# A change to a kernel

A Trainium2 kernel in raw Bass. Each change is traced through the code before it is run; then its result is given, and at the end why.

## The inputs

From the reference program:

~~~python
D_MODEL = 2048
BATCH = 1
SEQ = 256
DEPTH = 1
CHUNK = 64
Q_BLOCK = 128
D_MIX = D_MODEL
HGRN_WIDTH = D_MIX // 2
HGRN_DK = 128
HGRN_HEADS = HGRN_WIDTH // HGRN_DK
HGRN_DV = HGRN_WIDTH // HGRN_HEADS
FOX_WIDTH = D_MIX - HGRN_WIDTH
FOX_HEAD_DIM = 128
FOX_HEADS = FOX_WIDTH // FOX_HEAD_DIM
D_FF = ((8 * D_MODEL // 3 + 255) // 256) * 256
CONV_WIDTH = 3
EPS = 1e-6
FOX_GATE_BIAS_OFFSET = 2.0
IN_SIZES = (HGRN_HEADS * HGRN_DK, HGRN_HEADS * HGRN_DK, HGRN_WIDTH, HGRN_WIDTH,
            FOX_WIDTH, FOX_WIDTH, FOX_WIDTH, FOX_HEADS)
D_IN = sum(IN_SIZES)
DEPTH_2 = 2
N_MEM = 256
N_A_LAYERS = DEPTH_2 // 2
N_B_LAYERS = DEPTH_2 - N_A_LAYERS
HEAD_DIM = 128
MIX_WIDTH = D_MODEL
MEM_HEADS = 4
MEM_WIDTH = MEM_HEADS * HEAD_DIM
BRANCH_WIDTH = MIX_WIDTH - MEM_WIDTH
POOL_WINDOWS = (2, 4, 8, 16)
N_POOL_GROUPS = len(POOL_WINDOWS)
POOL_GROUP = BRANCH_WIDTH // N_POOL_GROUPS
MOBA_HEADS = BRANCH_WIDTH // HEAD_DIM
MOBA_BLOCK = 256
MOBA_TOPK = 3
Q_CHUNK = 64
def setup_inputs(seed=0):
    out = dict(first_inputs(seed))
    for name, value in second_inputs(seed + 1).items():
        if name != "x":
            out[name + "_2"] = value
    return out
def setup_inputs(seed=0):
    import zlib
    import numpy as np
    out = dict(_drawn_inputs(seed))
    spreads = {}
    factors = {'norm1_gain': 2.711,
     'hgrn_norm_gain': 6.517,
     'fox_gate_bias': 3.856,
     'norm2_gain': 4.063,
     'ffn_conv_b': 6.037,
     'final_norm_gain': 2.738,
     'mem_2': 3.74,
     'w_mem_kv_2': 3.602,
     'pool_scale_2': 8.0}
    for name, (base, spread) in spreads.items():
        noise = np.random.default_rng([zlib.crc32(name.encode()), seed]).standard_normal(out[name].shape)
        drawn = base * np.exp(spread * noise) if base else spread * noise
        out[name] = __import__('jax').numpy.asarray(drawn.astype(out[name].dtype))
    for name, factor in factors.items():
        out[name] = (out[name] * factor).astype(out[name].dtype)
    return out
~~~

## The kernel

This version passes the check below. Parts that the changes do not touch are left out, as marked.

~~~python
import concourse.bass as bass
from concourse import mybir
from contextlib import ExitStack
F32 = mybir.dt.float32
F32R = mybir.dt.float32r
BF16 = mybir.dt.bfloat16
U32 = mybir.dt.uint32
ALU = mybir.AluOpType
ACT = mybir.ActivationFunctionType
AX = mybir.AxisListType
P = 128
TOK = 256
TT = TOK // P
D = 2048
KT = D // P
HG = 1024
HH = HG // P
# ... lines 18 to 20 left out
FB = DFF // P
# ... lines 22 to 25 left out
PG = 3
WINDOWS = (2, 4, 8, 16)
PAD = 16
EPS = 1e-6
# ... lines 30 to 33 left out
SLOT = 2048
RAWS = 4
# ... lines 36 to 40 left out
        self.source, self.mats, self.form, self.rhs = source, mats, form, rhs
        self.tile0, self.chunk0 = first
        self.end = (self.tile0 + chunks * tpc, self.chunk0 + chunks)
def program(nc, A):
    ctx = ExitStack()
    with ctx:
        def sb(name, shape, dt=F32):
            return ctx.enter_context(nc.sbuf_tensor(name, shape, dt))
        def sem(name):
            return ctx.enter_context(nc.semaphore(name))
        ident = sb("ident", [P, P])
# ... lines 52 to 54 left out
        rowsel = sb("rowsel", [P, 6])
        headsel = sb("headsel", [P, HH])
        plainsel = sb("plainsel", [P, 2])
# ... lines 58 to 60 left out
        colv = sb("colv", [P, 321])
        convp = sb("convp", [P, FB, 4])
        epsr = sb("epsr", [P, 1])
# ... lines 64 to 66 left out
        lb = sb("lb", [P, HH])
        omlb = sb("omlb", [P, HH])
        lbt = sb("lbt", [P, 4, HH])
# ... lines 70 to 74 left out
        ssq = sb("ssq", [P, TT, 4])
        ssum = sb("ssum", [P, TT])
        nrs = sb("nrs", [P, 4, TT])
        nnm = sb("nnm", [P, TT])
# ... lines 79 to 85 stand in the diff
        K = 1024
        def at(name, kib, shape, dt=F32):
            return nc.alloc_sbuf_tensor_at(name, shape, dt, offset=base + int(kib * K))
        raw = at("raw", 0, [P, RAWS, SLOT])
        hl_ring = at("hl_ring", 32, [P, RINGS, 2, SLOT], F32R)
        hi, lo = hl_ring[:, :, 0, :], hl_ring[:, :, 1, :]
        xt = at("xt", 96, [P, TT, D])
        ahl = at("ahl", 112, [P, KT, 2, TOK], F32R)
# ... lines 94 to 100 stand in the diff
        memh, meml = memhl[:, :, 0, :], memhl[:, :, 1, :]
        normx = at("normx", 80, [P, TT, D])
        rowbuf = at("rowbuf", 176, [P, 2, D])
        ytmp = at("ytmp", 192, [P, 2, 512])
# ... lines 105 to 107 left out
        vrows = at("vrows", 192, [P, 3, P])
# ... lines 109 to 112 left out
        fwhi = at("fwhi", 176, [P, KT, P], F32R)
        fwlo = at("fwlo", 184, [P, KT, P], F32R)
# ... lines 115 to 123 left out
        def blocks(t, n=8):
            return t.rearrange("p (b t) -> p b t", t=TOK)
# ... lines 126 to 130 left out
        G = ctx.enter_context(nc.psum_tensor("G", [P, 4, 512], F32))
        SB = ctx.enter_context(nc.psum_tensor("SB", [P, 2, 512], F32))
        TB = ctx.enter_context(nc.psum_tensor("TB", [P, 512], F32))
        OB = ctx.enter_context(nc.psum_tensor("OB", [P, 512], F32))
        XP = [SB[:, 0, :], SB[:, 1, :], TB[:, :], OB[:, :]]
        memop = nc.dram_tensor("memop_scratch", (P, KT * 2 * TOK), F32R, kind="Internal").ap()
        memkv = nc.dram_tensor("memkv_scratch", (2, P, SLOT), F32, kind="Internal").ap()
        raw_loaded = [sem(f"raw_loaded{s}") for s in range(RAWS)]
        hi_ready, lo_ready, tile_used = sem("hi_ready"), sem("lo_ready"), sem("tile_used")
# ... lines 140 to 153 stand in the diff
        mem_saved, mem_back, row_loaded, res_seq = (sem("mem_saved"), sem("mem_back"), sem("row_loaded"), sem("res_seq"))
        fw_loaded, fb_loaded, fw_hi, fw_lo = sem("fw_loaded"), sem("fb_loaded"), sem("fw_hi"), sem("fw_lo")
        fg_done, fg_seq, fg_act, fw_zero = sem("fg_done"), sem("fg_seq"), sem("fg_act"), sem("fw_zero")
        sel_seq, gate_seq, fg_bias = sem("sel_seq"), sem("gate_seq"), sem("fg_bias")
        f_hi, f_lo, g_silu = sem("f_hi"), sem("f_lo"), sem("g_silu")
# ... lines 159 to 161 left out
        r_sq, r_stat, r_ln, r_rstd, r_seq, r_hi, r_lo = (sem("r_sq"), sem("r_stat"), sem("r_ln"), sem("r_rstd"),
                                                  sem("r_seq"), sem("r_hi"), sem("r_lo"))
        conv_c, conv_1, conv_2, conv_s, h_hi, h_lo = (
            sem("conv_c"), sem("conv_1"), sem("conv_2"), sem("conv_s"), sem("h_hi"), sem("h_lo"))
        s_sc, s_mx, s_exp, s_inv, s_p, s_t, s_tc, s_o, s_tmp = (
            sem("s_scores"), sem("s_max"), sem("s_exp"), sem("s_inv"), sem("s_probs"), sem("s_probsT"),
            sem("s_probsT_sb"), sem("s_out"), sem("s_out_sb"))
# ... lines 169 to 181 left out
        def std(w, col):
            v = kview(w)
            def source(c, t):
                return v[:, t * 8:t * 8 + 8, col + c * 256:col + (c + 1) * 256]
            return source
        def ffn_source(half):
            vg, vu = kview(A["w_ffn_gate"]), kview(A["w_ffn_up"])
            def source(c, t):
                n0 = half * HB * P + (c // 2) * 256
                return (vu if c % 2 else vg)[:, t * 8:t * 8 + 8, n0:n0 + 256]
# ... lines 192 to 194 left out
            def source(c, t):
                k = half * HB + 4 * t
                return v[:, k:k + min(4, HB - 4 * t), c * 512:(c + 1) * 512]
# ... lines 198 to 206 left out
            def source(c, t):
                return v[:, 4 * turn[t]:4 * turn[t] + 4, col + c * 512:col + (c + 1) * 512]
# ... lines 209 to 217 left out
        phases, tiles = {}, []
        at_ = [(0, 0)]
        def add(name, chunks, source, rhs, form="A", tpc=2, size=SLOT, mats=std_mats):
            p = phases[name] = Phase(name, chunks, tpc, size, source, mats, form, rhs, at_[0])
            at_[0] = p.end
            tiles.extend((p, c, t) for c in range(chunks) for t in range(tpc))
        def pairs(hl):
            return lambda k: hl[:, k, :, :]
        def mixed(k):
            return ahl[:, k, :, :] if k < HH else fox_span[:, :, k - HH, :]
        def gathered(k):
            if k >= BB:
# ... lines 230 to 236 stand in the diff
        add("in_fk", 4, std(A["w_in"], 5 * HG), act_ops)
        add("in_fq", 4, std(A["w_in"], 4 * HG), act_ops)
# ... lines 239 to 244 stand in the diff
            add(f"down{half}", 4, down_source(half), h_ops, form="F", tpc=6, size=(SLOT,) * 5 + (SLOT // 2,), mats=down_mats)
        add("mem_k1", 2, std(A["w_mem_kv"][1], 0), act_ops)
        add("in0", 4, std(A["w_in_2"][0], 2 * BR), second_ops)
        add("in0_branch", 6, std(A["w_in_2"][0], 0), second_ops)
# ... lines 249 to 258 left out
        order = list(phases.values())
# ... lines 260 to 271 left out
        def split(eng, act, n):
            if n >= len(tiles):
                return
            size, r, s = tile_size(tiles[n][0], tiles[n][2]), n % RAWS, n % RINGS
            if act:
                eng.wait_ge(raw_loaded[r], (n // RAWS + 1) * 16)
                if n >= RINGS:
                    eng.wait_ge(tile_used, n - RINGS + 1)
                eng.activation(hi[:, s, 0:size], raw[:, r, 0:size], ACT.Copy).then_inc(hi_ready, 1)
            else:
                eng.wait_ge(hi_ready, n + 1)
                eng.tensor_tensor(lo[:, s, 0:size], raw[:, r, 0:size], hi[:, s, 0:size].bitcast(F32),
                                  ALU.subtract).then_inc(lo_ready, 1)
        def cut_phase(eng, act, name, evict, between=None):
            p = phases[name]
            for c in range(p.chunks):
                for t in range(p.tpc):
                    m = c * p.tpc + t
                    split(eng, act, p.tile0 + m + 2)
                    if between is not None:
                        between(m)
# ... lines 293 to 299 stand in the diff
                order = [(mats[b], q) for q in range(len(mats[0][1])) for b in (0, 1)]
# ... lines 301 to 306 stand in the diff
                    eng.matmul(G[:, 2 * pair + b, :], hi[:, s, w], p.rhs(k), start=first and q == 0, stop=False)
                for (b, ks, width, col, first, final), q in order[g:g + 2]:
                    kt, k = ks[q]
                    w = slice(kt * width + col, kt * width + col + P)
# ... lines 311 to 317 stand in the diff
                pair = (p.chunk0 + c) % 2
                for t in range(p.tpc):
# ... lines 320 to 328 left out
                    if t == 0 and p.chunk0 + c >= 2:
                        eng.wait_ge(pair_free[pair], (p.chunk0 + c) // 2)
                    if name.startswith("down") and c == 0:
# ... lines 332 to 338 stand in the diff
                            st, sp = first and q == 0, final and q == len(ks) - 1
                            if p.form == "N":
                                w = slice(kt * width + col, kt * width + col + P)
                                out = G[:, 2 * pair + b // 2, b % 2 * TOK:(b % 2 + 1) * TOK]
                                eng.matmul(out, hi[:, s, w], xhl(k)[:, 0, :], start=st, stop=False)
                                eng.matmul(out, hi[:, s, w], xhl(k)[:, 1, :], start=False, stop=False)
                                last = eng.matmul(out, lo[:, s, w], xhl(k)[:, 0, :], start=False, stop=sp)
# ... lines 346 to 388 left out
        def copy_evict(eng, name, block0, blk=ablk):
# ... lines 390 to 401 left out
        def residual_evict(eng, name, alpha=None, ready=None, stats=False):
            p = phases[name]
            def evict(c):
                chunk_wait(eng, p, c)
                if c == 0 and ready is not None:
                    eng.wait_ge(x_res, ready)
                x = xt[:, :, c * 512:(c + 1) * 512]
                g = 2 * pair_of(p, c)
                if alpha is None:
                    left(eng.tensor_tensor(x, x, G[:, g:g + 2, :], ALU.add), p, c)
                else:
                    left(eng.scalar_tensor_tensor(x, x, alpha, G[:, g:g + 2, :], ALU.mult, ALU.add), p, c)
                if stats:
                    left_wait(eng, p, c)
                    for t in range(TT):
                        eng.bn_stats(lnst[:, t, c, :], x[:, t, :]).then_inc(t_bn, 1)
            return evict
# ... lines 419 to 422 left out
        GAINS = (0, 16, 32, 48)
        HIGHER, LOWER = (ah, ah, o2h, o2h), (al, al, o2l, o2l)
        def squares_evict(eng, name):
            p = phases[name]
            def evict(c):
                left_wait(eng, p, c)
                w = slice(c * 512, (c + 1) * 512)
                for t in range(TT):
                    ins = eng.activation(normx[:, t, w], xt[:, t, w], ACT.Square, accum_out=ssq[:, t, c:c + 1])
# ... lines 432 to 440 stand in the diff
            if u < 3:
# ... lines 442 to 448 stand in the diff
                eng.bn_aggr(lnmv[:, t, :], lnst[:, t, :, :].rearrange("p c s -> p (c s)")).then_inc(t_agg, 1)
            eng.wait_ge(t_agg, first + 2)
        def dve_scale(eng, u):
            if u in (1, 2):
                eng.wait_ge(t_sq, 4 * u)
                eng.tensor_reduce(ssum[:, :], ssq[:, :, :], AX.X, ALU.add).then_inc(t_sum, 1)
# ... lines 455 to 461 stand in the diff
            for t in range(TT):
                if u < 3:
                    ins = eng.tensor_scalar(normx[:, t, :], xt[:, t, :], nrs[:, u, t:t + 1], None, ALU.mult)
                else:
# ... lines 466 to 483 stand in the diff
                    eng.wait_ge(t_y, g + 1)
                    eng.activation(HIGHER[u][:, 2 * g:2 * g + 2, :], blocks(ytmp[:, g % 2, :]), ACT.Copy).then_inc(t_hi, 1)
                    continue
                eng.wait_ge(t_t, 8 * u + g + 1)
                for b in range(2):
                    k = 2 * g + b
                    ins = eng.activation(HIGHER[u][:, k, :], XP[g % 4][:, b * 256:(b + 1) * 256], ACT.Identity,
                                         scale=colv[:, GAINS[u] + k:GAINS[u] + k + 1])
                ins.then_inc(t_hi, 1)
        def dve_turn(eng, u, first):
# ... lines 494 to 533 left out
        FR = 6 * HH
# ... lines 535 to 539 left out
        def pe_heads(eng, H, first=0, end=None):
# ... lines 541 to 580 left out
        def act_heads(eng, H, first=0, end=None):
# ... lines 582 to 601 left out
        def dve_heads(eng, H, first=0, end=None):
# ... lines 603 to 663 left out
        state = [T0[:, 1280 + 384 * b:1664 + 384 * b].rearrange("p (a b) -> p a b", a=3) for b in range(2)]
        QD, KE, GS, OUT = rflat[:, 0, :], rflat[:, 1, :], rflat[:, 3, :], rflat[:, 0, :]
# ... lines 666 to 684 stand in the diff
                q, t = i % 4, i // 4
                sp.dma_start(A["result"][t * P:(t + 1) * P, q * 512:(q + 1) * 512], tok_res(q)[:, t, :]).then_inc(out_stored, 16)
            sp.wait_ge(out_stored, 8 * 16)
        @block.gpsimd
        def _(pool):
            count = [0]
            def link(ins):
# ... lines 692 to 704 stand in the diff
                src = v.rearrange("a (r p) -> (a r) p", p=P)
                pool.dma_start(vrows[r0:r0 + n, tile, :], src).then_inc(vec_loaded, 16)
            link(pool.memset(meanw[:, :], 1.0 / D))
# ... lines 708 to 724 left out
            pool.affine_select(out=rowsel[:, :], in_=rowsel[:, :], compare_op=ALU.is_ge, fill=0.0, base=HH - 1,
                               pattern=[[HH, 6]], channel_multiplier=-1).then_inc(sel_seq, 1)
            for j in range(6):
                pool.dma_start(fbias[j * HH:(j + 1) * HH, :], A["fox_bias"].rearrange("a h -> h a")).then_inc(fb_loaded, 16)
            pool.dma_start(fwraw[:, :, :], A["w_in"][:, 7 * HG:7 * HG + HH].rearrange("(t p) n -> p t n", p=P))\
                .then_inc(fw_loaded, 16)
            pool.wait_ge(vec_t, 1)
            pool.memset(fwhi[:, :, :].bitcast(F32), 0.0).then_inc(fw_zero, 1)
            pool.memset(fwlo[:, :, :].bitcast(F32), 0.0).then_inc(fw_zero, 1)
            def store(l, half):
                pool.dma_start(memkv[l][:, half * 1024:(half + 1) * 1024], stage[:, half * 1024:(half + 1) * 1024])\
# ... lines 736 to 749 stand in the diff
            bring_back(ahl)
            pool.wait_ge(tile_used, phases["down1"].end[0])
            pool.dma_start(rowbuf[:, 0, :], A["final"][0:1, :].broadcast_to([P, D])).then_inc(row_loaded, 16)
            phase_over(pool, "mem_k1")
            store(1, 0)
            pool.wait_ge(stored, 32)
            pool.wait_ge(t_lo, 24)
            pool.dma_start(memA, memkv[0]).then_inc(reloaded, 16)
            pool.wait_ge(tile_used, phases["pool"].end[0])
# ... lines 759 to 766 left out
            pool.wait_ge(stored, 64)
            pool.wait_ge(t_lo, 32)
            pool.dma_start(memB, memkv[1]).then_inc(reloaded, 16)
            pool.wait_ge(s_o, 28)
            for v, row in enumerate(("ln_g", "ln_b")):
                pool.dma_start(lnrow[:, v, :], A[row][1:2, :].broadcast_to([P, D])).then_inc(rows_loaded, 16)
            pool.wait_ge(rows_loaded, 32)
# ... lines 774 to 811 stand in the diff
                pe.matmul(TB[:, :], fwhi[:, k, :], ahl[:, k, :, :], start=k == 0, stop=False)
                last = pe.matmul(TB[:, 0:TOK], fwlo[:, k, :], ah[:, k, :], start=False, stop=k == KT - 1)
            last.then_inc(fg_done, 1)
# ... lines 815 to 876 left out
                    pe_heads(pe, fox, 4 + m, 5 + m)
            pe_phase(pe, "in_fk", between=beside_fk)
# ... lines 879 to 892 stand in the diff
                if m == 0:
                    pe.wait_ge(reloaded, 16)
# ... lines 895 to 897 left out
            pe_phase(pe, "in0_branch", between=beside_branch)
# ... lines 899 to 905 stand in the diff
            pe_phase(pe, "in1")
# ... lines 907 to 922 left out
            pe_phase(pe, "in1_q", between=beside_q)
            pe_phase(pe, "in1_gate", between=beside_gate)
            pe_phase(pe, "out1", halves=(((b_lo, 1),), ((b_lo, 2),), ((b_lo, 3),), ((b_lo, 5),)))
# ... lines 926 to 963 stand in the diff
                    act.activation(rflat[:, 1, :], rflat[:, 1, :], ACT.Sigmoid).then_inc(g_sig, 1)
# ... lines 965 to 967 left out
                if m == 5:
                    act.wait_ge(g_seq, 10)
                    act.activation(T0, B, ACT.Exp).then_inc(g_act, 1)
# ... lines 971 to 1021 left out
            def beside_g(m):
# ... lines 1023 to 1029 left out
                if m == 6:
                    silu_g(2)
                    act.wait_ge(s_tmp, HH)
                    act.activation(fox_hi[:, 4:8, :], ablk[:, 36:40, :], ACT.Copy).then_inc(f_hi, 1)
# ... lines 1034 to 1039 left out
            act.wait_ge(tile_used, phases["in_g"].end[0])
            for b in range(4):
                if b == 2:
# ... lines 1043 to 1050 stand in the diff
                def evict(c):
                    i, n = c // 2, c // 2 + b0
                    if c % 2 == 0:
                        act.wait_ge(gate_sum, n + 1)
                        for b in range(2):
                            f = 2 * n + b
                            act.activation(cbuf[:, b, :], gsum[:, b, :], ACT.Identity, scale=convp[:, f, 2:3],
                                           bias=convp[:, f, 3:4]).then_inc(conv_c, 1)
                    else:
                        act.wait_ge(conv_2, n + 1)
                        act.activation(sbuf_[:, :, :], cbuf[:, :, :], ACT.Silu).then_inc(conv_s, 1)
# ... lines 1062 to 1067 stand in the diff
            act_rstd(act, 2)
            cut_phase(act, True, "mem_k1", no_evict, between=turns(2))
            cut_phase(act, True, "in0", no_evict)
# ... lines 1071 to 1149 left out
        def _(dve):
            counts = {}
            def link(sm, ins):
                key = sm.name
                counts[key] = counts.get(key, 0) + 1
                ins.then_inc(sm, 1)
                dve.wait_ge(sm, counts[key])
            def kv_evict(name):
                p = phases[name]
                def evict(c):
                    chunk_wait(dve, p, c)
                    if name == "mem_k1":
                        dve.wait_ge(stored, 16)
# ... lines 1163 to 1217 stand in the diff
                    dve.wait_ge(g_sig, 1)
                    for h in range(HH):
                        f = head(rflat[:, 1, :], h)
                        ins = dve.tensor_scalar(f, f, omlb[:, h:h + 1], lb[:, h:h + 1], ALU.mult, ALU.add)
                    ins.then_inc(g_seq, 1)
# ... lines 1223 to 1229 stand in the diff
                                               ALU.mult, ALU.add).then_inc(g_seq, 1)
            def beside_i(m):
                if m == 0:
                    dve.wait_ge(fg_done, 1)
                    dve.wait_ge(fb_loaded, 96)
                    dve.tensor_scalar(fx, TB[0:FR, 0:TOK], fbias[0:FR, 0:1], None, ALU.add).then_inc(fg_bias, 1)
                    dve.wait_ge(fg_bias, 1)
                    dve.tensor_tensor(fx, fx, TB[0:FR, TOK:2 * TOK], ALU.add).then_inc(fg_seq, 1)
# ... lines 1238 to 1324 left out
            def beside_g(m):
# ... lines 1326 to 1333 left out
                if m == 7:
                    dve.wait_ge(f_hi, 2)
                    dve.tensor_tensor(fox_lo[:, 4:8, :], ablk[:, 36:40, :], fox_hi[:, 4:8, :].bitcast(F32),
                                      ALU.subtract).then_inc(f_lo, 1)
# ... lines 1338 to 1344 left out
            lower(0)
            gated(3)
# ... lines 1347 to 1354 stand in the diff
                b0 = int(name[-1]) * (HB // 2)
                def evict(c):
                    i, n = c // 2, c // 2 + b0
                    if c % 2 == 0:
# ... lines 1359 to 1366 left out
                        for b in range(2):
                            dve.wait_ge(conv_1, n * 2 + (b + 1))
                            ins = dve.scalar_tensor_tensor(cbuf[:, b, 2:TOK], gsum[:, b, 0:TOK - 2],
                                                           convp[:, 2 * n + b, 0:1],
                                                           cbuf[:, b, 2:TOK], ALU.mult, ALU.add)
                        ins.then_inc(conv_2, 1)
                    else:
# ... lines 1374 to 1378 left out
                        dve.wait_ge(up_mul, n + 1)
                        dve.wait_ge(h_hi, n + 1)
# ... lines 1381 to 1386 stand in the diff
            dve_scale(dve, 2)
            cut_phase(dve, False, "mem_k1", kv_evict("mem_k1"), between=turns(2))
# ... lines 1389 to 1569 left out
~~~

## The check

Each version is built for the chip and then run in the instruction-level simulator with its race detector on. The run must end, and the outputs must be finite and agree with the reference within bounds. A version can fail by a data race, a semaphore race, a deadlock, NaN or inf, wrong values, a read of memory that it has not written, or a refusal by the build. The simulator fills memory that was never written with NaN and refuses most reads of bytes that still belong to an earlier tile.

## Change 1, to the kernel above

~~~diff
--- before.py
+++ after.py
@@ -79,7 +79,6 @@
         lnst = sb("lnst", [P, TT, 4, 6])
         lnmv = sb("lnmv", [P, TT, 2])
         lnrs = sb("lnrs", [P, TT])
-        lnnm = sb("lnnm", [P, TT])
         fwraw = sb("fwraw", [P, KT, HH])
         base = (nc.sbuf_base + 31) // 32 * 32
         ctx.enter_context(nc.sbuf_tensor("fence", [P, 200 * 256], F32))
@@ -94,7 +93,6 @@
         ah, al = ahl[:, :, 0, :], ahl[:, :, 1, :]
         scr = at("scr", 112, [P, 4, SLOT])
         arena = at("arena", 144, [P, 7, SLOT])
-        memtok = at("memtok", 112, [P, TT, D])
         ops2 = at("ops2", 144, [P, KT, 2, TOK], F32R)
         o2h, o2l = ops2[:, :, 0, :], ops2[:, :, 1, :]
         memhl = at("memhl", 144, [P, KT, 2, TOK], F32R)
@@ -140,14 +138,16 @@
         pair_free = [sem("pair_free0"), sem("pair_free1")]
         consts, ident_ready = sem("consts"), sem("ident_ready")
         pool_seq = sem("pool_seq")
-        vec_loaded, x_loaded = sem("vec_loaded"), sem("x_loaded")
-        mem_loaded = [sem(f"mem_loaded{q}") for q in range(4)]
+        vec_loaded = sem("vec_loaded")
+        x_loaded = [sem(f"x_loaded{i}") for i in range(3)]
+        mem_loaded, gain_loaded, gain_t, gain_ready = sem("mem_loaded"), sem("gain_loaded"), sem("gain_t"), sem("gain_ready")
         vec_t, vec_ready = sem("vec_t"), sem("vec_ready")
-        in_t, mem_hi, mem_lo, x_ready = sem("in_t"), sem("mem_hi"), sem("mem_lo"), sem("x_ready")
+        in_t, mem_hi, mem_lo = sem("in_t"), sem("mem_hi"), sem("mem_lo")
+        x_square, x_root, x_rstd, x_sum, x_half = sem("x_square"), sem("x_root"), sem("x_rstd"), sem("x_sum"), sem("x_half")
         lb_chain = sem("lb_chain")
         lb_exp = sem("lb_exp")
         stored, reloaded, out_stored = sem("stored"), sem("reloaded"), sem("out_stored")
-        x0_sq, t_sq, t_sum, t_ln, t_rs, t_nm, t_xn = (sem("x0_sq"), sem("t_sq"), sem("t_sum"), sem("t_ln"), sem("t_rs"),
+        t_sq, t_sum, t_ln, t_rs, t_nm, t_xn = (sem("t_sq"), sem("t_sum"), sem("t_ln"), sem("t_rs"),
                                                       sem("t_nm"), sem("t_xn"))
         t_t, t_y, t_hi, t_lo = sem("t_turned"), sem("t_y"), sem("t_hi"), sem("t_lo")
         t_bn, t_agg, x_res = sem("t_bn"), sem("t_agg"), sem("x_res")
@@ -230,7 +230,6 @@
                 return opx[:, k - BB, :, :]
             return opx[:, MH + k, :, :] if k < HH else ops2[:, k, :, :]
         mem_ops, act_ops, h_ops, pool_ops, second_ops = (pairs(memhl), pairs(ahl), pairs(hhl), pairs(phl), pairs(ops2))
-        add("mem_k0", 2, std(A["w_mem_kv"][0], 0), mem_ops)
         add("in_f", 4, std(A["w_in"], HG), act_ops)
         add("in_q", 4, std(A["w_in"], 0), act_ops)
         add("in_i", 2, full_source(A["w_in"], 2 * HG), act_ops, form="F", tpc=4, mats=full_mats)
@@ -239,6 +238,7 @@
         add("in_v", 2, full_source(A["w_in"], 6 * HG), act_ops, form="F", tpc=4, mats=full_mats)
         add("in_g", 4, std(A["w_in"], 3 * HG), act_ops)
         add("out", 4, full_source(A["w_out"], 0, (2, 3, 0, 1)), mixed, form="F", tpc=4, mats=turned_mats)
+        add("mem_k0", 2, std(A["w_mem_kv"][0], 0), mem_ops)
         add("mem_v0", 1, full_source(A["w_mem_kv"][0], 512), mem_ops, form="F", tpc=4, mats=full_mats)
         for half in range(2):
             add(f"ffn{half}", HB, ffn_source(half), act_ops)
@@ -293,7 +293,7 @@
                 evict(c)
         def no_evict(c):
             pass
-        def alternate(eng, p, pair, s, c, t):
+        def alternate(eng, p, pair, s, c, t, hook=None):
             mats = p.mats(c, t)
             last = None
             if len(mats) == 2:
@@ -301,6 +301,8 @@
             else:
                 order = [(mats[0], q) for q in range(len(mats[0][1]))]
             for g in range(0, len(order), 2):
+                if hook is not None:
+                    hook(g // 2)
                 for (b, ks, width, col, first, final), q in order[g:g + 2]:
                     kt, k = ks[q]
                     w = slice(kt * width + col, kt * width + col + P)
@@ -311,7 +313,7 @@
                     last = eng.matmul(G[:, 2 * pair + b, 0:TOK], lo[:, s, w], p.rhs(k)[:, 0, :], start=False,
                                       stop=final and q == len(ks) - 1)
             return last
-        def pe_phase(eng, name, between=None, halves=None):
+        def pe_phase(eng, name, between=None, halves=None, hook=None):
             p = phases[name]
             xhl = p.rhs
             for c in range(p.chunks - (name == "out1")):
@@ -332,7 +334,7 @@
                         eng.wait_ge(h_lo, HB // 2 * int(name[-1]) + min(2 * t + 2, HB // 2))
                     last = None
                     if p.form == "A":
-                        last = alternate(eng, p, pair, s, c, t)
+                        last = alternate(eng, p, pair, s, c, t, hook if m == 0 else None)
                     for b, ks, width, col, first, final in p.mats(c, t) if p.form != "A" else ():
                         bank = 2 * pair + b
                         for q, (kt, k) in enumerate(ks):
@@ -432,9 +434,7 @@
                 ins.then_inc(t_sq, 1)
             return evict
         def act_rstd(eng, u):
-            if u == 0:
-                eng.wait_ge(x0_sq, 2)
-            elif u < 3:
+            if u < 3:
                 eng.wait_ge(t_sum, u)
             else:
                 eng.wait_ge(t_agg, 2)
@@ -442,7 +442,7 @@
                 eng.activation(nrs[:, u, :], ssum[:, :], ACT.Ln, scale=1.0 / D, bias=epsr[:, 0:1]).then_inc(t_ln, 1)
             else:
                 eng.activation(nrs[:, u, :], lnmv[:, :, 1], ACT.Ln, bias=epsl[:, 0:1]).then_inc(t_ln, 1)
-            eng.wait_ge(t_ln, u + 1)
+            eng.wait_ge(t_ln, u)
             eng.activation(nrs[:, u, :], nrs[:, u, :], ACT.Exp, scale=-0.5).then_inc(t_rs, 1)
         def aggregate(eng, first):
             for t in range(TT):
@@ -455,7 +455,7 @@
             if u == 3:
                 eng.wait_ge(t_bn, 8)
                 aggregate(eng, 0)
-            eng.wait_ge(t_rs, u + 1)
+            eng.wait_ge(t_rs, u)
             if u == 3:
                 eng.scalar_tensor_tensor(nnm[:, :], lnmv[:, :, 0], -1.0, nrs[:, 3, :], ALU.mult, ALU.mult).then_inc(t_nm, 1)
                 eng.wait_ge(t_nm, 1)
@@ -466,18 +466,22 @@
                     ins = eng.tensor_scalar(normx[:, t, :], xt[:, t, :], nrs[:, u, t:t + 1], nnm[:, t:t + 1],
                                             ALU.mult, ALU.add)
                 ins.then_inc(t_xn, 1)
+        def pe_turn_group(eng, u, g):
+            if u == 0 and g == 4:
+                eng.wait_ge(x_half, 3)
+            if u and g == 0:
+                eng.wait_ge(t_xn, 2 * u)
+            if g >= 4:
+                eng.wait_ge(t_y if u == 3 else t_lo, g - 3 if u == 3 else 8 * u + g - 3)
+            for k in range(2):
+                for t in range(TT):
+                    kk = 2 * g + k
+                    last = eng.transpose(XP[g % 4][:, k * 256 + t * P:k * 256 + (t + 1) * P],
+                                         normx[:, t, kk * P:(kk + 1) * P], ident[:, :])
+            last.then_inc(t_t, 1)
         def pe_turn(eng, u, first):
             for g in range(first, first + 4):
-                if g == 0:
-                    eng.wait_ge(t_xn, 2 * (u + 1))
-                if g >= 4:
-                    eng.wait_ge(t_y if u == 3 else t_lo, g - 3 if u == 3 else 8 * u + g - 3)
-                for k in range(2):
-                    for t in range(TT):
-                        kk = 2 * g + k
-                        last = eng.transpose(XP[g % 4][:, k * 256 + t * P:k * 256 + (t + 1) * P],
-                                             normx[:, t, kk * P:(kk + 1) * P], ident[:, :])
-                last.then_inc(t_t, 1)
+                pe_turn_group(eng, u, g)
         def act_turn(eng, u, first):
             for g in range(first, first + 4):
                 if u == 3:
@@ -666,19 +670,11 @@
         block = ctx.enter_context(nc.Block())
         @block.sync
         def _(sp):
-            for q in range(4):
-                for j in range(TT):
-                    sp.dma_start(memtok[:, j, q * 512:(q + 1) * 512],
-                                 A["mem"][j * P:(j + 1) * P, q * 512:(q + 1) * 512]).then_inc(mem_loaded[q], 16)
-            p = phases["mem_k0"]
-            for j in range(1, 4):
-                src = p.source(j // 2, j % 2)
-                dst = raw[:, j, :].rearrange("p (t n) -> p t n", t=src.shape[1])
-                sp.dma_start(dst, src).then_inc(raw_loaded[j], 16)
-                if j == 1:
-                    for t in range(TT):
-                        sp.dma_start(xt[:, t, :], A["x"][t * P:(t + 1) * P, :]).then_inc(x_loaded, 16)
-            for p in order[1:]:
+            sp.dma_start(xt[:, 0, :], A["x"][0:P, :]).then_inc(x_loaded[0], 16)
+            for i in range(2):
+                w = slice(i * 1024, (i + 1) * 1024)
+                sp.dma_start(xt[:, 1, w], A["x"][P:2 * P, w]).then_inc(x_loaded[1 + i], 16)
+            for p in order:
                 sp_phase(sp, p.name)
             for i in range(8):
                 sp.wait_ge(l_out, i + 1)
@@ -692,13 +688,13 @@
                 count[0] += 1
                 ins.then_inc(pool_seq, 1)
                 pool.wait_ge(pool_seq, count[0])
+            link(pool.memset(epsr[:, :], EPS))
             link(pool.memset(ident[:, :], 0.0))
             pool.affine_select(out=ident[:, :], in_=ident[:, :], compare_op=ALU.not_equal, fill=1.0, base=0,
                                pattern=[[-1, P]], channel_multiplier=1).then_inc(ident_ready, 1)
-            link(pool.memset(epsr[:, :], EPS))
             link(pool.memset(epsl[:, :], LN_EPS))
             link(pool.memset(one1[:, :], 1.0))
-            rows = ((A["norm1"], 0, 0, 16), (A["norm2"], 0, 16, 16), (A["final"], 0, 32, 16), (A["ln_g"], 0, 48, 32),
+            rows = ((A["norm2"], 0, 16, 16), (A["final"], 0, 32, 16), (A["ln_g"], 0, 48, 32),
                     (A["ln_b"], 0, 80, 32), (A["pool_scale"], 0, 112, 12), (A["conv_w"][0:2], 1, 0, 88),
                     (A["lbp"], 1, 88, 16), (A["hgain"], 1, 104, 1), (A["conv_w"][2:3], 2, 0, 44), (A["conv_b"], 2, 44, 44))
             for v, tile, r0, n in rows:
@@ -736,14 +732,14 @@
                     .then_inc(stored, 16)
             def bring_back(dst):
                 pool.dma_start(dst[:, :, :, :].rearrange("p k h t -> p (k h t)"), memop).then_inc(mem_back, 16)
+            pool.wait_ge(s_o, HH)
+            for t in range(TT):
+                pool.dma_start(normx[:, t, :], A["mem"][t * P:(t + 1) * P, :]).then_inc(mem_loaded, 16)
             pool.wait_ge(mem_lo, 8)
-            pool.wait_ge(tile_used, 2)
             pool.dma_start(memop, memhl[:, :, :, :].rearrange("p k h t -> p (k h t)")).then_inc(mem_saved, 16)
             phase_over(pool, "mem_k0")
             store(0, 0)
             pool.wait_ge(mem_saved, 16)
-            pool.wait_ge(r_lo, 4)
-            bring_back(memhl)
             left_wait(pool, phases["mem_v0"], 0)
             store(0, 1)
             pool.wait_ge(tile_used, phases["ffn1"].end[0])
@@ -774,38 +770,32 @@
         @block.tensor
         def _(pe):
             pe.wait_ge(ident_ready, 1)
-            for g in range(8):
-                if g % 2 == 0:
-                    pe.wait_ge(mem_loaded[g // 2], 32)
-                if g >= 4:
-                    pe.wait_ge(mem_lo, g - 3)
-                for k in range(2):
-                    for t in range(TT):
-                        kk = 2 * g + k
-                        last = pe.transpose(XP[g % 4][:, k * 256 + t * P:k * 256 + (t + 1) * P],
-                                            memtok[:, t, kk * P:(kk + 1) * P], ident[:, :])
-                last.then_inc(in_t, 1)
+            pe.wait_ge(gain_loaded, 16)
+            pe.transpose(G[:, 3, 0:16], vrows[0:16, 0, :], ident[0:16, 0:16]).then_inc(gain_t, 1)
+            pe.wait_ge(x_half, 2)
+            pe_turn(pe, 0, 0)
             def turns(u):
                 def beside(m):
                     if m in (1, 2):
-                        if u == 0 and m == 1:
-                            pe.wait_ge(vec_ready, 1)
                         pe_turn(pe, u, 4 * (m - 1))
                 return beside
             def normed(u):
                 return (((t_lo, 8 * u + 4),), ((t_lo, 8 * u + 8),))
-            first_turns = turns(0)
-            def beside_first(m):
+            def first_tile(k):
+                if k and k % 2 == 0:
+                    pe_turn_group(pe, 0, 3 + k // 2)
+                if k % 2 == 0:
+                    pe.wait_ge(t_lo, k // 2 + 1)
+            def beside_f(m):
                 if m == 0:
+                    pe_turn_group(pe, 0, 7)
+                if m == 1:
                     pe.wait_ge(consts, 1)
-                    pe.wait_ge(mem_lo, 8)
-                    pe.wait_ge(vec_loaded, 11 * 16)
+                    pe.wait_ge(vec_loaded, 10 * 16)
                     for v, n in enumerate((124, 105, 88)):
                         last = pe.transpose(XP[0][:, v * P:v * P + n], vrows[0:n, v, :], ident[0:n, 0:n])
                     last.then_inc(vec_t, 1)
-                first_turns(m)
-            pe_phase(pe, "mem_k0", between=beside_first, halves=(((mem_lo, 4),), ((mem_lo, 8),)))
-            pe_phase(pe, "in_f", halves=normed(0))
+            pe_phase(pe, "in_f", between=beside_f, halves=((), ((t_lo, 8),)), hook=first_tile)
             pe_phase(pe, "in_q")
             pe.wait_ge(fw_lo, 1)
             for k in range(KT):
@@ -879,14 +869,30 @@
             pe_phase(pe, "in_fq", between=beside_fq)
             pe_phase(pe, "in_v", between=beside_v)
             pe_phase(pe, "in_g", between=beside_g)
-            pe_phase(pe, "out", halves=(((f_lo, 1),), ((f_lo, 2),), ((r_lo, 2),), ((r_lo, 4),)))
-            pe.wait_ge(mem_back, 16)
+            def beside_out(m):
+                if m not in (2, 3):
+                    return
+                if m == 2:
+                    pe.wait_ge(s_tmp, HH)
+                    pe.wait_ge(mem_loaded, 32)
+                for g in range(4 * (m - 2), 4 * (m - 2) + 4):
+                    if g >= 4:
+                        pe.wait_ge(mem_lo, g - 3)
+                    for k in range(2):
+                        for t in range(TT):
+                            kk = 2 * g + k
+                            last = pe.transpose(XP[g % 4][:, k * 256 + t * P:k * 256 + (t + 1) * P],
+                                                normx[:, t, kk * P:(kk + 1) * P], ident[:, :])
+                    last.then_inc(in_t, 1)
+            pe_phase(pe, "out", between=beside_out, halves=(((f_lo, 1),), ((f_lo, 2),), ((r_lo, 2),), ((r_lo, 4),)))
+            pe.wait_ge(mem_lo, 8)
+            pe_phase(pe, "mem_k0")
             pe_phase(pe, "mem_v0", between=turns(1))
             pe_phase(pe, "ffn0", halves=normed(1))
             pe_phase(pe, "down0")
             pe_phase(pe, "ffn1")
             pe_phase(pe, "down1")
-            pe.wait_ge(mem_back, 32)
+            pe.wait_ge(mem_back, 16)
             pe_phase(pe, "mem_k1", between=turns(2))
             pe_phase(pe, "in0", halves=normed(2))
             def beside_branch(m):
@@ -899,7 +905,7 @@
             pe_phase(pe, "in0_gate")
             pe_phase(pe, "pool")
             pe_phase(pe, "out0", halves=(((pm_l, 2),), ((pm_l, 3),), ((pm_l, 4),), ((a_lo, 1),)))
-            pe.wait_ge(mem_back, 48)
+            pe.wait_ge(mem_back, 32)
             pe_phase(pe, "mem_v1", between=turns(3))
             pe_phase(pe, "kvs_k", halves=normed(3))
             pe_phase(pe, "kvs_v")
@@ -926,38 +932,41 @@
             pe_last_chunk(pe, "out1")
         @block.scalar
         def _(act):
-            p = phases["mem_k0"]
-            act.dma_start(raw[:, 0, :].rearrange("p (t n) -> p t n", t=8), p.source(0, 0)).then_inc(raw_loaded[0], 16)
-            for g in range(8):
-                act.wait_ge(in_t, g + 1)
-                act.activation(memh[:, 2 * g:2 * g + 2, :], blocks(XP[g % 4]), ACT.Copy).then_inc(mem_hi, 1)
-                if g == 3:
-                    split(act, True, 0)
+            act.dma_start(vrows[0:16, 0, :], A["norm1"].rearrange("a (r p) -> (a r) p", p=P)).then_inc(gain_loaded, 16)
+            act.wait_ge(ident_ready, 1)
+            act.activation(lnrs[:, 0:1], epsr[:, 0:1], ACT.Sqrt)
+            act.wait_ge(x_loaded[0], 16)
+            act.activation(normx[:, 0, :], xt[:, 0, :], ACT.Square, accum_out=ssum[:, 0:1]).then_inc(x_square, 1)
+            act.wait_ge(x_square, 1)
+            act.activation(nrs[:, 0, 0:1], ssum[:, 0:1], ACT.Sqrt, scale=1.0 / D, bias=epsr[:, 0:1]).then_inc(x_root, 1)
+            for i in range(2):
+                w = slice(i * 1024, (i + 1) * 1024)
+                act.wait_ge(x_loaded[1 + i], 16)
+                act.activation(normx[:, 1, w], xt[:, 1, w], ACT.Square, accum_out=ssq[:, 1, i:i + 1]).then_inc(x_square, 1)
+            act.wait_ge(x_sum, 1)
+            act.activation(nrs[:, 0, 1:2], ssum[:, 1:2], ACT.Sqrt, scale=1.0 / D, bias=epsr[:, 0:1]).then_inc(x_root, 1)
+            act.wait_ge(x_rstd, 2)
+            act.activation(normx[:, 1, 1024:2048], xt[:, 1, 1024:2048], ACT.Copy, scale=nrs[:, 0, 1:2]).then_inc(x_half, 1)
+            split(act, True, 0)
+            act.wait_ge(gain_ready, 1)
+            act_turn(act, 0, 0)
+            act_turn(act, 0, 4)
             split(act, True, 1)
-            act.wait_ge(consts, 1)
-            act.wait_ge(x_loaded, 32)
-            for t in range(TT):
-                act.activation(normx[:, t, :], xt[:, t, :], ACT.Square, accum_out=ssum[:, t:t + 1]).then_inc(x0_sq, 1)
-            act_rstd(act, 0)
             def turns(u):
                 def beside(m):
                     if m in (1, 2):
                         act_turn(act, u, 4 * (m - 1))
                 return beside
-            first_turns = turns(0)
-            def beside_first(m):
-                if m == 1:
-                    act.wait_ge(vec_ready, 1)
-                first_turns(m)
-            cut_phase(act, True, "mem_k0", no_evict, between=beside_first)
-            act.wait_ge(lb_chain, 3)
-            act.activation(lbt[:, 2:4, :], lbt[:, 0:2, :], ACT.Exp).then_inc(lb_exp, 1)
-            act.wait_ge(fw_loaded, 16)
-            act.wait_ge(fw_zero, 2)
-            for j in range(6):
-                ins = act.activation(fwhi[:, :, j * HH:(j + 1) * HH], fwraw[:, :, :], ACT.Copy)
-            ins.then_inc(fw_hi, 1)
-            cut_phase(act, True, "in_f", no_evict)
+            def beside_f(m):
+                if m == 3:
+                    act.wait_ge(lb_chain, 3)
+                    act.activation(lbt[:, 2:4, :], lbt[:, 0:2, :], ACT.Exp).then_inc(lb_exp, 1)
+                    act.wait_ge(fw_loaded, 16)
+                    act.wait_ge(fw_zero, 2)
+                    for j in range(6):
+                        ins = act.activation(fwhi[:, :, j * HH:(j + 1) * HH], fwraw[:, :, :], ACT.Copy)
+                    ins.then_inc(fw_hi, 1)
+            cut_phase(act, True, "in_f", no_evict, between=beside_f)
             def beside_q(m):
                 if m == 0:
                     phase_over(act, "in_f")
@@ -1043,8 +1052,16 @@
                     silu_g(3)
                 act.wait_ge(r_seq, 5 + b)
                 act.activation(ah[:, 2 * b:2 * b + 2, :], ablk[:, 2 * b:2 * b + 2, :], ACT.Copy).then_inc(r_hi, 1)
-            cut_phase(act, True, "out", squares_evict(act, "out"))
+            def beside_out(m):
+                if m in (2, 3):
+                    for g in range(4 * (m - 2), 4 * (m - 2) + 4):
+                        act.wait_ge(in_t, g + 1)
+                        if g == 0:
+                            act.wait_ge(r_lo, 4)
+                        act.activation(memh[:, 2 * g:2 * g + 2, :], blocks(XP[g % 4]), ACT.Copy).then_inc(mem_hi, 1)
+            cut_phase(act, True, "out", squares_evict(act, "out"), between=beside_out)
             act_rstd(act, 1)
+            cut_phase(act, True, "mem_k0", no_evict)
             cut_phase(act, True, "mem_v0", full_evict(act, "mem_v0", mem_values), between=turns(1))
             def ffn_evict(name):
                 b0 = int(name[-1]) * (HB // 2)
@@ -1062,6 +1079,7 @@
                         act.wait_ge(up_mul, n + 1)
                         act.activation(hh[:, 2 * i:2 * i + 2, :], hv[:, :, :], ACT.Copy).then_inc(h_hi, 1)
                 return evict
+            act.wait_ge(mem_saved, 16)
             for half in range(2):
                 cut_phase(act, True, f"ffn{half}", ffn_evict(f"ffn{half}"))
                 cut_phase(act, True, f"down{half}", squares_evict(act, "down1") if half else no_evict)
@@ -1163,55 +1181,59 @@
                     dst = blocks(stage[:, c * 512:(c + 1) * 512])
                     left(fold(dve, dst, pair_of(p, c)), p, c)
                 return evict
-            for g in range(8):
-                dve.wait_ge(mem_hi, g + 1)
-                dve.tensor_tensor(meml[:, 2 * g:2 * g + 2, :], blocks(XP[g % 4]),
-                                  memh[:, 2 * g:2 * g + 2, :].bitcast(F32), ALU.subtract).then_inc(mem_lo, 1)
-                if g == 3:
-                    split(dve, False, 0)
+            dve.wait_ge(gain_t, 1)
+            dve.tensor_copy(colv[:, 0:16], G[:, 3, 0:16]).then_inc(gain_ready, 1)
+            dve.wait_ge(x_root, 1)
+            dve.reciprocal(nrs[:, 0, 0:1], nrs[:, 0, 0:1]).then_inc(x_rstd, 1)
+            dve.wait_ge(x_rstd, 1)
+            dve.tensor_scalar(normx[:, 0, :], xt[:, 0, :], nrs[:, 0, 0:1], None, ALU.mult).then_inc(x_half, 1)
+            dve.wait_ge(x_square, 3)
+            dve.tensor_tensor(ssum[:, 1:2], ssq[:, 1, 0:1], ssq[:, 1, 1:2], ALU.add).then_inc(x_sum, 1)
+            dve.wait_ge(x_root, 2)
+            dve.reciprocal(nrs[:, 0, 1:2], nrs[:, 0, 1:2]).then_inc(x_rstd, 1)
+            dve.wait_ge(x_rstd, 2)
+            dve.tensor_scalar(normx[:, 1, 0:1024], xt[:, 1, 0:1024], nrs[:, 0, 1:2], None, ALU.mult).then_inc(x_half, 1)
+            split(dve, False, 0)
+            dve.wait_ge(gain_ready, 1)
+            dve_turn(dve, 0, 0)
+            dve_turn(dve, 0, 4)
             split(dve, False, 1)
-            dve.wait_ge(consts, 1)
-            dve_scale(dve, 0)
             def turns(u):
                 def beside(m):
                     if m in (1, 2):
                         dve_turn(dve, u, 4 * (m - 1))
                 return beside
-            first_turns = turns(0)
-            def beside_first(m):
-                if m == 0:
+            def beside_f(m):
+                if m == 1:
+                    dve.wait_ge(consts, 1)
                     dve.wait_ge(vec_t, 1)
-                    dve.tensor_copy(colv[:, 0:124], XP[0][:, 0:124])
+                    dve.tensor_copy(colv[:, 16:124], XP[0][:, 16:124])
                     dve.tensor_copy(colv[:, 124:229], XP[0][:, P:P + 105])
                     dve.tensor_copy(colv[:, 229:317], XP[0][:, 2 * P:2 * P + 88]).then_inc(vec_ready, 1)
                     dve.wait_ge(vec_ready, 1)
-                first_turns(m)
-            cut_phase(dve, False, "mem_k0", kv_evict("mem_k0"), between=beside_first)
-            dve.tensor_copy(convp[:, :, 0:2], colv[:, 124:212].rearrange("p (j b) -> p b j", j=2))
-            dve.tensor_copy(convp[:, :, 2:4], colv[:, 229:317].rearrange("p (j b) -> p b j", j=2))
-            p0, p1 = colv[:, 212:220], colv[:, 220:228]
-            link(lb_chain, dve.tensor_tensor(lbt[:, 2, :], p0, p1, ALU.max))
-            dve.tensor_tensor(lbt[:, 0, :], p0, lbt[:, 2, :], ALU.subtract).then_inc(lb_chain, 1)
-            dve.tensor_tensor(lbt[:, 1, :], p1, lbt[:, 2, :], ALU.subtract).then_inc(lb_chain, 1)
-            counts[lb_chain.name] = 3
-            dve.wait_ge(lb_exp, 1)
-            link(lb_chain, dve.tensor_tensor(lbt[:, 0, :], lbt[:, 2, :], lbt[:, 3, :], ALU.add))
-            link(lb_chain, dve.reciprocal(lbt[:, 1, :], lbt[:, 0, :]))
-            link(lb_chain, dve.tensor_tensor(lb[:, :], lbt[:, 2, :], lbt[:, 1, :], ALU.mult))
-            link(lb_chain, dve.tensor_scalar(omlb[:, :], lb[:, :], -1.0, 1.0, ALU.mult, ALU.add))
-            dve.wait_ge(fw_hi, 1)
-            for j in range(6):
-                w = slice(j * HH, (j + 1) * HH)
-                ins = dve.tensor_tensor(fwlo[:, :, w], fwraw[:, :, :], fwhi[:, :, w].bitcast(F32), ALU.subtract)
-            ins.then_inc(fw_lo, 1)
-            dve.wait_ge(sel_seq, 2)
-            link(gate_seq, dve.tensor_reduce(plainsel[0:FR, :], rowsel[0:FR, :].rearrange("p (a b) -> p a b", a=2), AX.X, ALU.add))
-            link(gate_seq, dve.tensor_scalar(rowsel[0:FR, 3:6], rowsel[0:FR, 3:6], -1.0, None, ALU.mult))
-            dve.tensor_reduce(headsel[0:FR, :], ident[0:FR, 0:FR].rearrange("p (j h) -> p h j", j=6), AX.X, ALU.add)\
-                .then_inc(sel_seq, 1)
-            def beside_f(m):
-                if m == 1:
-                    dve.wait_ge(mem_saved, 16)
+                    dve.tensor_copy(convp[:, :, 0:2], colv[:, 124:212].rearrange("p (j b) -> p b j", j=2))
+                    dve.tensor_copy(convp[:, :, 2:4], colv[:, 229:317].rearrange("p (j b) -> p b j", j=2))
+                    p0, p1 = colv[:, 212:220], colv[:, 220:228]
+                    link(lb_chain, dve.tensor_tensor(lbt[:, 2, :], p0, p1, ALU.max))
+                    dve.tensor_tensor(lbt[:, 0, :], p0, lbt[:, 2, :], ALU.subtract).then_inc(lb_chain, 1)
+                    dve.tensor_tensor(lbt[:, 1, :], p1, lbt[:, 2, :], ALU.subtract).then_inc(lb_chain, 1)
+                    counts[lb_chain.name] = 3
+                if m == 3:
+                    dve.wait_ge(lb_exp, 1)
+                    link(lb_chain, dve.tensor_tensor(lbt[:, 0, :], lbt[:, 2, :], lbt[:, 3, :], ALU.add))
+                    link(lb_chain, dve.reciprocal(lbt[:, 1, :], lbt[:, 0, :]))
+                    link(lb_chain, dve.tensor_tensor(lb[:, :], lbt[:, 2, :], lbt[:, 1, :], ALU.mult))
+                    link(lb_chain, dve.tensor_scalar(omlb[:, :], lb[:, :], -1.0, 1.0, ALU.mult, ALU.add))
+                    dve.wait_ge(fw_hi, 1)
+                    for j in range(6):
+                        w = slice(j * HH, (j + 1) * HH)
+                        ins = dve.tensor_tensor(fwlo[:, :, w], fwraw[:, :, :], fwhi[:, :, w].bitcast(F32), ALU.subtract)
+                    ins.then_inc(fw_lo, 1)
+                    dve.wait_ge(sel_seq, 2)
+                    link(gate_seq, dve.tensor_reduce(plainsel[0:FR, :], rowsel[0:FR, :].rearrange("p (a b) -> p a b", a=2), AX.X, ALU.add))
+                    link(gate_seq, dve.tensor_scalar(rowsel[0:FR, 3:6], rowsel[0:FR, 3:6], -1.0, None, ALU.mult))
+                    dve.tensor_reduce(headsel[0:FR, :], ident[0:FR, 0:FR].rearrange("p (j h) -> p h j", j=6), AX.X, ALU.add)\
+                        .then_inc(sel_seq, 1)
             cut_phase(dve, False, "in_f", copy_evict(dve, "in_f", 8), between=beside_f)
             def beside_q(m):
                 if m == 0:
@@ -1223,7 +1245,6 @@
                 if m == 3:
                     dve.wait_ge(g_act, 1)
                     dve.tensor_scalar(rflat[:, 1, :], rflat[:, 1, :], -1.0, 1.0, ALU.mult, ALU.add).then_inc(g_seq, 1)
-                    dve.wait_ge(stored, 16)
                 if m in (3, 4):
                     for h in range(4 * (m - 3), 4 * (m - 3) + 4):
                         dve.tensor_tensor_scan(head(B, h), scanmask[:, :], head(T0, h), 0.0,
@@ -1347,8 +1368,15 @@
             lower(1)
             lower(2)
             lower(3)
-            cut_phase(dve, False, "out", residual_evict(dve, "out"))
+            def beside_out(m):
+                if m in (2, 3):
+                    for g in range(4 * (m - 2), 4 * (m - 2) + 4):
+                        dve.wait_ge(mem_hi, g + 1)
+                        dve.tensor_tensor(meml[:, 2 * g:2 * g + 2, :], blocks(XP[g % 4]),
+                                          memh[:, 2 * g:2 * g + 2, :].bitcast(F32), ALU.subtract).then_inc(mem_lo, 1)
+            cut_phase(dve, False, "out", residual_evict(dve, "out"), between=beside_out)
             dve_scale(dve, 1)
+            cut_phase(dve, False, "mem_k0", kv_evict("mem_k0"))
             cut_phase(dve, False, "mem_v0", no_evict, between=turns(1))
             def ffn_evict(name):
                 p = phases[name]
@@ -1381,6 +1409,8 @@
                         dve.tensor_tensor(hl[:, 2 * i:2 * i + 2, :], hv[:, :, :], hh[:, 2 * i:2 * i + 2, :].bitcast(F32),
                                           ALU.subtract).then_inc(h_lo, 1)
                 return evict
+            dve.wait_ge(mem_saved, 16)
+            dve.wait_ge(stored, 16)
             for half in range(2):
                 cut_phase(dve, False, f"ffn{half}", ffn_evict(f"ffn{half}"))
                 cut_phase(dve, False, f"down{half}", residual_evict(dve, f"down{half}"))
~~~

### Trace

1. The hunks in order.
 - `lnnm` and `memtok` are dropped.
 - Semaphores: `x_loaded` becomes three; new are `gain_*`, `x_square`, `x_root`, `x_rstd`, `x_sum`, `x_half`; `x_ready` and `x0_sq` go.
 - Phase `mem_k0` moves behind `out`.
 - `alternate` and `pe_phase` take a `hook`.
 - `act_rstd`, `dve_scale` and the turn waits shift by one; `pe_turn_group` is split out.
 - SP loads `xt` in three DMAs, then runs every phase through `sp_phase`.
 - Pool: `epsr` comes first, norm1 leaves `rows`, `mem` loads into `normx` after `s_o` 8, and one `bring_back` goes.
 - PE: gain transpose into `G[:, 3, 0:16]`, first turns, `first_tile`, `beside_f`, `beside_out`; `mem_back` 32/48 become 16/32.
 - ACT and DVE: new norm preamble, and `beside_f`, `beside_out`, `mem_saved` and `stored` waits.

2. Shifted counters. `t_ln`, `t_rs` and `t_xn` are no longer touched for u=0. For u=1, `t_ln` reaches 1 and `wait_ge(t_ln, u)` asks 1; `t_rs` asks 1; `t_xn` gets two increments (one per t) and PE asks `2 * u` = 2. For u=3: 3, 3 and 6. `t_t`, `t_hi` and `t_lo` still count eight for u=0 because `pe_turn_group`, `act_turn` and `dve_turn` run groups 0 to 7. These close.

3. Gain path. ACT's DMA fills `vrows[0:16, 0, :]`, PE waits `gain_loaded` 16, and transposes into G bank 3. DVE waits `gain_t`, copies to `colv[:, 0:16]`, and increments `gain_ready`. Could in_f overwrite bank 3 too early? Chunk 0 uses pair 0, banks 0 and 1. Chunk 1 follows tile 1, whose `halves` demand `t_lo` 8, and DVE raises `t_lo` only after `dve.wait_ge(gain_ready, 1)`. Closed. The other rows are ten entries, matching `10 * 16`, and the later copy takes only columns 16:124.

4. `epsr`. The ACT `Sqrt` reads `epsr` after `ident_ready` 1. Pool's `link(pool.memset(epsr...))` waits for its own completion before ident is produced, so the write precedes the read.

5. Input squares. ACT waits `x_loaded[0]`, squares `xt[:, 0, :]` into `normx[:, 0, :]`, and brings `ssum[:, 0:1]`; `x_square` = 1 is waited, then Sqrt gives `x_root` = 1. DVE waits `x_root` 1, takes the reciprocal, waits `x_rstd` 1, and overwrites `normx[:, 0, :]`. The write after the Square is ordered by `x_root`. For t=1, ACT's two Squares bring `x_square` to 3, DVE adds (`x_sum` 1), ACT's Sqrt gives `x_root` 2, and DVE's reciprocal gives `x_rstd` 2. Each of these four semaphores has one incrementing engine. `x_half` does not, so it is followed next.

6. `x_half` has three increments:
 - A: DVE, `dve.tensor_scalar(normx[:, 0, :], ...).then_inc(x_half, 1)`.
 - B: DVE, `dve.tensor_scalar(normx[:, 1, 0:1024], ...).then_inc(x_half, 1)`, behind `x_rstd` 2.
 - C: ACT, `act.activation(normx[:, 1, 1024:2048], ...).then_inc(x_half, 1)`, behind `x_rstd` 2.
 PE executes `pe.wait_ge(x_half, 2)` and then `pe_turn(pe, 0, 0)`. Groups 0 to 3 read kk = 0..7, which is columns 0:1024 of both token tiles, so PE needs A and B. A is complete before C can start: DVE's queue is strict FIFO, and A's value is one step ahead of the second reciprocal. Is B before C?

7. Test of that question. After `x_rstd` reaches 2, DVE's wait and ACT's wait both open. B runs on DVE, C on ACT. No semaphore leads from B to ACT before C: ACT's last wait before C is `act.wait_ge(x_rstd, 2)`, raised by the reciprocal ahead of B. None leads from C to DVE before B. The Trainium skill's architecture overview says the engines are independent processors that synchronise only through semaphores. So A + C = 2 satisfies the wait with B unfinished, and PE's group 0 would transpose `normx[:, 1, 0:128]` while B writes it. Does another wait cover it? PE has `ident_ready` and `gain_loaded` before, neither tied to B. `gain_t` and `gain_ready` come before B. Nothing closes it.

8. Likely timing. B is fp32 SBUF to SBUF with 1024 elements and runs in a 2-port mode, well under a microsecond by the cost rows; C is 1024 elements at 0.833 ns plus a fixed cost, about a microsecond or more. B will usually finish first, so the numbers would probably be right. The order is nevertheless not enforced, and the wait at 2 can be met by {A,B} or {A,C}. A race detector judges order, not duration. The group 4 wait at 3 needs all three and is sound.

9. Early deadlock check. Tile 0: ACT and DVE do `split` 0 before their turns, so `hi_ready` and `lo_ready` reach 1. A form A tile has 8 ks and 16 order entries, giving hook values 0..7. Value 0 waits `t_lo` 1; 2 turns group 4 and waits 2; 4 turns group 5 and waits 3; 6 turns group 6 and waits 4. Group 7 follows in `beside_f(0)`, its exact place in the loop being in left-out lines. Groups 4 to 6 need `t_lo` 1 to 3, which groups 0 to 2 provide. No cycle appears. `split` 1 follows group 7, and PE needs it only for tile 1.

10. `beside_f` at 1 and 3: DVE's `lb_chain` 3 at m=1 precedes ACT's m=3; ACT's `fw_zero` needs `vec_t` from PE at m=1. ACT's split 5 needs `tile_used` 3, which needs PE tile 2 only. DVE's m=3 waits follow ACT's m=3. No cycle.

11. `beside_out`. ACT writes Squares into `normx` at evict(0), after its own `in_t` 8 wait at m=3, so PE has finished reading mem. `memh` is written after `r_lo` 4. Pool's load into `normx` follows `s_o` 8; the tensors that share 80..96 KiB during the heads are in left-out lines.

12. `memop` saving follows `mem_lo` 8. ACT and DVE wait `mem_saved` 16 before ffn0. The DVE wait on `stored` 16 can come while both stores are in flight on one semaphore, and the DMA page warns about exactly that sharing. The earlier version also had a wait at 32 after a third store, so this place is the weaker suspicion and comes much later. `mem_back` now has two uses, 16 and 32, which matches.

13. Ranking. The first fault met is `pe.wait_ge(x_half, 2)`, at the start of the PE stream, present on every schedule as an unordered pair of increments from two engines. The underlying overlap on `normx[:, 1, 0:1024]` is a data race, but it arises through a count that either engine's increment can complete, so the semaphore race is the expected report. The `stored` wait is second. The forecast is a semaphore race.

Verdict before the run: it fails with a semaphore race (chance of passing: 12 in 100).

### Result

The version failed with a semaphore race.

~~~text
SemaphoreRace: PE (I-924) waits for semaphore $129 x_half >= 2, which can be met by DVE (I-13974) (incremented it to 1), DVE (I-13980) (incremented it to 2) and also by DVE (I-13974) (incremented it to 1), Activation (I-12228) (incremented it to 3): on hardware the wait may pass after either.
~~~

## Trying a fix

Steps 6 and 7 found it: PE (I-924) asks `x_half` >= 2; I-13974 is A, I-13980 is B, and Activation's I-12228 is C. C moves to ACT-only `x_root`. Step 12's `stored` suspicion is the same slip, so Pool orders its two stores.

~~~diff
--- before.py
+++ after.py
@@ -469,5 +469,5 @@
         def pe_turn_group(eng, u, g):
             if u == 0 and g == 4:
-                eng.wait_ge(x_half, 3)
+                eng.wait_ge(x_root, 3)
             if u and g == 0:
                 eng.wait_ge(t_xn, 2 * u)
@@ -741,4 +741,5 @@
             store(0, 0)
             pool.wait_ge(mem_saved, 16)
+            pool.wait_ge(stored, 16)
             left_wait(pool, phases["mem_v0"], 0)
             store(0, 1)
@@ -947,5 +948,5 @@
             act.activation(nrs[:, 0, 1:2], ssum[:, 1:2], ACT.Sqrt, scale=1.0 / D, bias=epsr[:, 0:1]).then_inc(x_root, 1)
             act.wait_ge(x_rstd, 2)
-            act.activation(normx[:, 1, 1024:2048], xt[:, 1, 1024:2048], ACT.Copy, scale=nrs[:, 0, 1:2]).then_inc(x_half, 1)
+            act.activation(normx[:, 1, 1024:2048], xt[:, 1, 1024:2048], ACT.Copy, scale=nrs[:, 0, 1:2]).then_inc(x_root, 1)
             split(act, True, 0)
             act.wait_ge(gain_ready, 1)
~~~

`x_half` now counts only A and B, so 2 proves columns 0:1024 ready. `x_root` reaches 3 only with C, which follows both root waits through `x_rstd`. The Pool wait puts the second store's increment after the first's, and the first store depends on nothing later, so no cycle arises. A space overlap or an order in left-out lines remains the main risk. Chance of passing: 72 in 100.

The patched version passed the check.

The run confirms that nothing is left for the check to report with all three hunks in. It does not test the `stored` hunk alone, and the patched version was not run on a chip. The patch cures the fault: ACT's copy still runs beside DVE's scale. It gives up only the overlap of Pool's first two stores, `store(0, 0)` and `store(0, 1)`.

## Why change 1 failed

The rule, from the message, is that a wait may not be met by different sets of increments. Before the change PE waited for `t_xn` 2 ahead of group 0, and both increments came from DVE's own scaling, so no other engine could fill that count.

A chip could be harmed. The Trainium skill's architecture page says the engines are independent and synchronise only through semaphores, so PE could transpose `normx[:, 1, 0:1024]` while DVE is still writing it. The cost rows make DVE the likely first finisher, so wrong data would be rare; not run.

The trace in hindsight. The forecast was right, and steps 6 and 7 decided it. One detail of step 6 is false: A is not one step ahead of the second reciprocal, since the `x_sum` add stands between them. A still comes first in DVE's queue, so the conclusion holds.

Step 12's doubt about `stored` was sound for the failing version as far as the printed lines show; `full_evict` and `left_wait`, which might order the two stores, are left out. `mem_k0` had moved next to `mem_v0`, so `store(0, 1)` could be in flight with `store(0, 0)` while DVE waits for 16. The patched version adds `pool.wait_ge(stored, 16)` before the second store. Before the change DVE waited for 16 soon after `in_f`, long before `mem_v0`. The message does not test this.

Step 9 rests on the unprinted `std_mats`, step 10 on the unprinted `RINGS`, and step 3 on how `halves` is consumed. Step 11 left the overlap at 80 to 96 KiB open; the patched version passed with that load unchanged.

To carry over. When a wait asks for less than a semaphore's full total, check each increment that it does not count and that could stand in for a counted one: it must be ordered after the wait, or after the increments that the wait counts. If it is ordered after neither, give it another semaphore, add the order, or wait for the full total.
